# A change to a kernel

A Trainium2 kernel in Tile. Each change is traced through the code before it is run; then its result is given, and at the end why.

## The inputs

From the reference program:

~~~python
D_MODEL = 1024
BATCH = 1
SEQ = 1024
DEPTH = 2
N_MIXERS = 2
N_A_LAYERS = (DEPTH + 1) // 2
N_B_LAYERS = DEPTH // 2
CHUNK = 128
GATE_WIDTH = D_MODEL
GATE_GROUPS = 8
GATE_GROUP_DIM = GATE_WIDTH // GATE_GROUPS
WINDOW_DILATIONS = ((128, 1), (512, 4), (2048, 16))
N_DIL_GROUPS = len(WINDOW_DILATIONS)
ATT_HEADS = 8
HEAD_DIM = 64
ATT_WIDTH = ATT_HEADS * HEAD_DIM
N_BUCKETS = 32
MAX_EXACT = N_BUCKETS // 2
REL_MAX_DISTANCE = max(w for w, _ in WINDOW_DILATIONS)
D_FF = 4 * D_MODEL
EPS = 1e-6
NEG_INF = -1e30
kernel_name = "interleaved_gmlp_dilated_attention_trunk"
_drawn_inputs = setup_inputs
def setup_inputs(seed: int = 0) -> dict:
    key = jax.random.key(seed)
    ks = jax.random.split(key, 16)
    f32 = jnp.float32
    nrm = lambda k, shape, s: jax.random.normal(k, shape, f32) * s
    qkv_cols = 3 * N_DIL_GROUPS * ATT_HEADS * HEAD_DIM
    return {
        "x": jax.random.normal(ks[0], (BATCH, SEQ, D_MODEL), f32),
        "mix_norm_g": 1.0 + nrm(ks[1], (DEPTH, D_MODEL), 0.05),
        "mlp_norm_g": 1.0 + nrm(ks[2], (DEPTH, D_MODEL), 0.05),
        "final_norm_g": 1.0 + nrm(ks[3], (D_MODEL,), 0.05),
        "a_w_in": nrm(ks[4], (N_A_LAYERS, D_MODEL, 2 * GATE_WIDTH), D_MODEL ** -0.5),
        "a_ln_g": 1.0 + nrm(ks[5], (N_A_LAYERS, GATE_WIDTH), 0.05),
        "a_ln_b": nrm(ks[6], (N_A_LAYERS, GATE_WIDTH), 0.02),
        "a_w_s": nrm(ks[7], (N_A_LAYERS, GATE_GROUPS, CHUNK, CHUNK), CHUNK ** -0.5),
        "a_b_s": 1.0 + nrm(ks[8], (N_A_LAYERS, GATE_GROUPS, CHUNK), 0.1),
        "a_w_out": nrm(ks[9], (N_A_LAYERS, GATE_WIDTH, D_MODEL), GATE_WIDTH ** -0.5),
        "b_w_qkv": nrm(ks[10], (N_B_LAYERS, D_MODEL, qkv_cols), D_MODEL ** -0.5),
        "b_w_out": nrm(ks[11], (N_B_LAYERS, ATT_WIDTH, D_MODEL), ATT_WIDTH ** -0.5),
        "rel_bias": nrm(ks[12], (N_BUCKETS, N_DIL_GROUPS * ATT_HEADS), 0.5),
        "w_up": nrm(ks[13], (DEPTH, D_MODEL, D_FF), D_MODEL ** -0.5),
        "w_down": nrm(ks[14], (DEPTH, D_FF, D_MODEL), D_FF ** -0.5),
    }
def setup_inputs(seed=0):
    import zlib
    import numpy as np
    out = dict(_drawn_inputs(seed))
    spreads = {}
    factors = {'a_ln_g': 2.7, 'a_ln_b': 6.621}
    for name, (base, spread) in spreads.items():
        noise = np.random.default_rng([zlib.crc32(name.encode()), seed]).standard_normal(out[name].shape)
        drawn = base * np.exp(spread * noise) if base else spread * noise
        out[name] = __import__('jax').numpy.asarray(drawn.astype(out[name].dtype))
    for name, factor in factors.items():
        out[name] = (out[name] * factor).astype(out[name].dtype)
    return out
~~~

## The kernel

This version passes the check below. Parts that the changes do not touch are left out, as marked.

~~~python
from contextlib import ExitStack
import numpy as np
import concourse.bass as bass
import concourse.tile as tile
from concourse import mybir
from concourse._compat import with_exitstack
from concourse.masks import make_identity
F32 = mybir.dt.float32
F32R = mybir.dt.float32r
AF = mybir.ActivationFunctionType
ALU = mybir.AluOpType
PSUM = bass.MemoryType.PSUM
DRAM = bass.MemoryType.DRAM
P = 128
D = 1024
S = 1024
HALF = 512
KT = D // P
EPS = 1e-6
NEG = 1e30
BIG = 3.0e38
DIL = (1, 4, 16)
VEC = 384
def half(s):
    return slice(s * HALF, (s + 1) * HALF)
def blk(b, n=1):
    return slice(b * P, (b + n) * P)
class Event:
    def __init__(self):
        self.t = None
class Flow:
    def __init__(self):
        self.t, self.side = 0.0, []
    def add(self, gen, after=0.0):
        self.side.append([gen, (None, self.t + after)])
    def pe(self, ns):
        self.t += ns
    def ready(self, s):
        ev, at = s[1]
        if ev is None:
            return at
        return None if ev.t is None else ev.t + at
    def step(self, s):
        try:
            w = next(s[0])
            s[1] = (w[0], w[1]) if isinstance(w, tuple) else (None, self.t + w)
        except StopIteration:
            self.side.remove(s)
    def pump(self):
        while True:
            for s in self.side:
                at = self.ready(s)
                if at is not None and at <= self.t:
                    self.step(s)
                    break
            else:
                return
    def run(self, ns):
        self.t += ns
        self.pump()
    def until(self, there):
        while not there():
            at = [a for a in (self.ready(s) for s in self.side) if a is not None]
            self.t = max(self.t, min(at))
            self.pump()
    def drain(self):
        while self.side:
            at = [a for a in (self.ready(s) for s in self.side) if a is not None]
            self.t = max(self.t, min(at))
            self.pump()
ORDER = (1, 2, 0)
COL = 0.422
TRANSPOSE = 115.0
PRIO = 60
MMB = 3
NT = 11
LAT = dict(sum=2600.0, rms=2600.0, tile=1600.0, gate=8500.0, soft=4700.0, turn=4200.0, fe=1300.0, v=2000.0, qk=4000.0, merge=2600.0, out=700.0, fex=3.0, ve=1600.0)
@with_exitstack
def trunk(ctx: ExitStack, tc: tile.TileContext, xT, w_u, w_v, w_o, w_s, b_s, w_qkv, w_bo, rel,
          w_up, w_dn, w_dl, vecs, onehot, outT):
    nc = tc.nc
    flow = Flow()
    const = ctx.enter_context(tc.tile_pool(name="const", bufs=1))
    slots = ctx.enter_context(tc.tile_pool(name="slots", bufs=38))
    wpool = ctx.enter_context(tc.tile_pool(name="wpool", bufs=8))
    tpool = ctx.enter_context(tc.tile_pool(name="tpool", bufs=8))
    small = ctx.enter_context(tc.tile_pool(name="small", bufs=4))
    psm = ctx.enter_context(tc.tile_pool(name="psm", bufs=MMB, space=PSUM))
    psa = ctx.enter_context(tc.tile_pool(name="psa", bufs=8 - MMB, space=PSUM))
    dram = ctx.enter_context(tc.tile_pool(name="dram", bufs=2, space=DRAM))
    ctx.enter_context(tc.manual_schedule(engines={mybir.EngineType.PE}))
    def temp():
        return tpool.tile([P, HALF], F32, tag="t", name="t", bufs=NT)
    def spare():
        return tpool.tile([P, HALF], F32, tag="b", name="b", bufs=2)
    def rtemp():
        return tpool.tile([P, HALF], F32R, tag="t", name="tr", bufs=NT)
    def slot(shape=(P, S), dtype=F32, name="s"):
        return slots.tile(list(shape), dtype, tag="s", name=name)
    class Pair:
        def __init__(self, t):
            self.hi, self.lo = t[:, 0, :], t[:, 1, :]
        def split(self, src):
            n = src.shape[1]
            split(self.hi[:, 0:n], self.lo[:, 0:n], src)
            return self
        def both(self):
            return self.hi, self.lo
    def pair(name="y"):
        return Pair(slot((P, 2, HALF), F32R, name))
    def wpair(name="wp"):
        return Pair(wpool.tile([P, 2, HALF], F32R, tag="w", name=name))
    def raw():
        return tpool.tile([P, HALF], F32, tag="r", name="r", bufs=4)
    def load(src, t=None):
        src, n = src if isinstance(src, list) else [src], 0
        t = raw() if t is None else t
        for x in src:
            nc.sync.dma_start(t[:, n:n + x.shape[1]], x)
            n += x.shape[1]
        return t[:, 0:n]
    def mm_bank():
        return psm.tile([P, HALF], F32, tag="mm", name="mm")
    def at_bank():
        return psa.tile([P, HALF], F32, tag="at", name="at")
    def matmul(out, lhsT, rhs, passes=1, **kw):
        nc.tensor.matmul(out, lhsT, rhs, **kw)
        n = 1
        for d in rhs.shape[1:]:
            n *= d
        flow.pe(max(n, 64) * COL * passes)
    def transpose(out, src):
        nc.tensor.transpose(out, src, ident)
        flow.pe(TRANSPOSE)
    vec = const.tile([P, 7, KT], F32, name="vec")
    nc.scalar.dma_start(vec, vecs)
    ident = const.tile([P, P], F32, name="ident")
    make_identity(nc, ident)
    ones = const.tile([P, P], F32, name="ones")
    nc.vector.memset(ones, 1.0)
    scalars = small.tile([P, 2], F32, name="scalars", bufs=1)
# ... lines 142 to 145 left out
    def split(hi, lo, src):
        nc.scalar.activation(hi, src, AF.Copy)
        nc.vector.tensor_tensor(lo, src, hi.bitcast(F32), op=ALU.subtract)
    def weight(src, place=None):
        place = place or (lambda name: wpool.tile([P, D], F32R, tag="w", name=name))
        lo, hi = place("wlo"), place("whi")
        for i in range(2):
            split(hi[:, half(i)], lo[:, half(i)], load(src[:, half(i)]))
        return hi, lo
    def mm(bank, w, cols, x, ks=None):
        hi, lo = w
        n = len(cols)
        for k in range(n) if ks is None else ks:
            c = cols[k]
            flow.until(lambda: len(x) > k)
            matmul(bank, hi[:, c], x[k][0], start=(k == 0), stop=False)
            matmul(bank, hi[:, c], x[k][1], start=False, stop=False)
            matmul(bank, lo[:, c], x[k][0], start=False, stop=(k == n - 1))
            flow.pump()
    KCOLS = [blk(k) for k in range(KT)]
    def rsqrt(src, scale, out=None):
        n = src.shape[1]
        sd = small.tile([P, n], F32, tag="sd", name="sd")
        nc.scalar.activation(sd, src, AF.Sqrt, bias=eps, scale=scale)
        v = small.tile([P, n], F32, tag="rv", name="rv")
        nc.vector.tensor_scalar(v, src, scale, EPS, op0=ALU.mult, op1=ALU.add)
        r = small.tile([P, n], F32, tag="rr", name="rr")
        nc.vector.reciprocal(r, sd)
        a = small.tile([P, n], F32, tag="ra", name="ra")
        nc.vector.tensor_tensor(a, r, v, op=ALU.mult)
        nc.vector.scalar_tensor_tensor(a, a, -0.5, r, op0=ALU.mult, op1=ALU.mult)
        q = small.tile([P, n], F32, tag="rq", name="rq") if out is None else out
        nc.vector.scalar_tensor_tensor(q, a, 1.5, r, op0=ALU.add, op1=ALU.mult)
        return q
    class Square:
        def __init__(self, cols, two=False):
            self.cols, self.acc, self.two = cols, None, two
            self.n = cols.stop - cols.start
        def add(self, k):
            sq = temp()[:, 0:self.n]
            nc.scalar.activation(sq, h[k][:, self.cols], AF.Square)
            if k == 0:
                self.acc = sq
                self.parts = [sq]
            elif self.two and k in (1, KT - 1):
                self.parts.append(sq)
            elif self.two and k % 2:
                nc.vector.tensor_tensor(self.parts[1], self.parts[1], sq, op=ALU.add)
            elif k < KT - 1:
                nc.gpsimd.tensor_tensor(self.acc, self.acc, sq, op=ALU.add)
            elif self.n < HALF:
                self.parts.append(sq)
            else:
                nc.vector.tensor_tensor(self.acc, self.acc, sq, op=ALU.add)
        def rms(self, out=None):
            ps = at_bank()
            nb = self.n // P
            for b in range(nb):
                for i, x in enumerate(self.parts):
                    matmul(ps[:, b:b + 1], x[:, blk(b)], ones[:, 0:1], passes=2, start=(i == 0),
                           stop=(i == len(self.parts) - 1))
            with tc.high_priority(offset=PRIO):
                return rsqrt(ps[:, 0:nb], 1.0 / D, out)
    class Direct(Square):
        def __init__(self, cols):
            super().__init__(cols)
            self.parts, self.ps = [], [at_bank() for _ in range(self.n // P)]
        def add(self, k):
            sq = temp()[:, 0:self.n]
            nc.scalar.activation(sq, h[k][:, self.cols], AF.Square)
            self.parts.append(sq)
            if k > 1:
                self.sum(k - 2)
        def sum(self, k):
            for b, ps in enumerate(self.ps):
                matmul(ps[:, 0:1], self.parts[k][:, blk(b)], ones[:, 0:1], passes=2, start=k == 0, stop=k == KT - 1)
        def rms(self, out=None):
            for k in range(KT - 2, KT):
                self.sum(k)
            with tc.high_priority(offset=PRIO):
                v = temp()[:, 0:len(self.ps)]
                for b, ps in enumerate(self.ps):
                    nc.vector.tensor_copy(v[:, b:b + 1], ps[:, 0:1])
                return rsqrt(v, 1.0 / D, out)
    def spread(r):
        pb = at_bank()
        for b in range(r.shape[1]):
            transpose(pb[:, blk(b)], r[:, b:b + 1].to_broadcast([P, P]))
        return pb
    def normed(sq, gi, out):
        r = sq.rms()
        yield LAT["rms"]
        pb = spread(r)
        for k in range(KT):
            t = temp()
            nc.vector.scalar_tensor_tensor(t, h[k][:, sq.cols], vec[:, gi, k:k + 1], pb, op0=ALU.mult, op1=ALU.mult)
            hi, lo = pair().both()
            split(hi, lo, t)
            yield LAT["tile"]
            out.append((hi, lo))
    def start_norm(sq, gi):
        out = []
        flow.add(normed(sq, gi, out), LAT["sum"])
        return out
    def add_h(o, cols, ps):
        x = h[o][:, cols]
        nc.vector.tensor_tensor(x, x, ps, op=ALU.add)
    LAG = 3
    def lagged(n, load, w, cols, out, ys):
        lag = len(w)
        for s in range(2):
            b = [at_bank() if s or m >= MMB else mm_bank() for m in range(lag)]
            for k in range(len(cols)):
                for m in range(lag):
                    mm(b[m], w[m], cols, ys[s], (k,))
                    if k == len(cols) - 1:
                        out(m, s, b[m])
        for m in range(lag, n):
            both(load(m), cols, ys, lambda s, b: out(m, s, b))
    def both(w, cols, ys, out):
        for s in range(2):
            b = mm_bank()
            mm(b, w, cols, ys[s])
            out(s, b)
    SEVEN = (5, 6, 1, 7, 3, 2, 4)
    def three(bank, w, c, x, start, stop, own=slice(0, HALF), **kw):
        matmul(bank, w.hi[:, c], x.hi[:, own], start=start, stop=False, **kw)
        matmul(bank, w.hi[:, c], x.lo[:, own], start=False, stop=False, **kw)
        matmul(bank, w.lo[:, c], x.hi[:, own], start=False, stop=stop, **kw)
    def product(bank, w, xs, more=False):
        for k, x in enumerate(xs):
            three(bank, w, blk(k), x, not more and k == 0, k == len(xs) - 1, skip_group_check=True)
            flow.pump()
    def mixed():
        got = []
        def one():
            if not got:
                two = slot((P, 2, HALF), F32, "r2")
                got.extend([raw(), two[:, 1, :], raw(), two[:, 0, :]])
            return got.pop()
        return one
    class Weights:
        def __init__(self, src, own=None, place=None, late=(2, 5, 6, 7, 3)):
            self.own, self.place, self.late = own or raw, place or wpair, late
            self.w = {}
            self.r = {ij: load(src(*ij), self.own()) for ij in ((1, 0), (1, 1), (0, 0), (0, 1))}
        def __getitem__(self, p):
            return self.w[p]
        def split(self, p, src):
            self.w[p] = self.place().split(src)
# ... lines 296 to 310 left out
    FIRST = (3, 6, 2, 7, 5)
    def ahead(w):
        it = w.steps() if w else iter(())
        return lambda: next(it, None)
    def plain(src):
        w = {}
        for j in range(2):
            for i in range(2):
                w[i, j] = wpair().split(load(src(i, j)))
        return w
    def up(layer, q):
        return lambda i, j: w_up[layer, q, i, j]
    def classical(x, first, s, banks):
        for n, (j, k) in enumerate((j, k) for j in range(2) for k in range(4)):
            xs = x.blocks[j, s]
            flow.until(lambda: len(xs) > k)
            for t, b in enumerate(banks):
                three(b, first[t // 2][t % 2, j], blk(k), xs[k], n == 0, n == 7)
                flow.pump()
    class Terms:
        def __init__(self):
            self.blocks = {(j, s): [] for j in range(2) for s in range(2)}
            self.t = {1: self.blocks[0, 0], 2: self.blocks[1, 0], 3: self.blocks[1, 1], 4: [], 5: [], 6: [], 7: []}
            self.kept, self.formed = [], False
        def first(self, sq, gi):
            r = sq.rms()
            yield LAT["rms"]
            pb = spread(r)
            for k in range(KT):
                if k < 4:
                    self.kept.append(slot((P, 2, HALF), F32, "keep"))
                y = self.kept[k % 4][:, k // 4, :]
                nc.vector.scalar_tensor_tensor(y, h[k][:, sq.cols], vec[:, gi, k:k + 1], pb, op0=ALU.mult, op1=ALU.mult)
                x = pair().split(y)
                yield LAT["tile"]
                self.blocks[k // 4, 0].append(x)
                if k >= 4:
                    nc.gpsimd.tensor_tensor(y, y, self.kept[k % 4][:, 0, :], op=ALU.subtract)
        def second(self, sq, gi, then=None):
            r = sq.rms()
            yield 2 * LAT["rms"]
            pb = spread(r)
            raws = [slot((P, 2, HALF), F32, "raws") for _ in range(4)]
            for j in range(2):
                for k in range(4):
                    o, y = 4 * j + k, raws[k][:, j, :]
                    nc.vector.scalar_tensor_tensor(y, h[o][:, sq.cols], vec[:, gi, o:o + 1], pb, op0=ALU.mult, op1=ALU.mult)
                    x = pair().split(y)
                    yield LAT["tile"]
# ... lines 360 to 363 left out
            for k in range(5):
# ... lines 365 to 369 left out
                if k:
                    for p, t in zip((5, 6), sums[k - 1]):
                        self.t[p].append(pair(f"t{p}").split(t))
                yield LAT["tile"]
            for z, y in zip(raws, self.kept):
                nc.gpsimd.tensor_tensor(y[:, 0, :], z[:, 1, :], z[:, 0, :], op=ALU.subtract)
                nc.gpsimd.tensor_tensor(y[:, 1, :], y[:, 1, :], y[:, 0, :], op=ALU.subtract)
            self.formed = True
        def rest(self):
            flow.until(lambda: self.formed)
            for k, x in enumerate(self.kept):
                t3, t4 = x[:, 0, :], x[:, 1, :]
                if k == 3:
                    t4 = temp()
                    nc.gpsimd.tensor_copy(t4, x[:, 1, :])
                self.t[7].append(pair("t3").split(t3))
                self.t[4].append(pair("t4").split(t4))
    def start_terms(sq, s, gi, terms, *then):
        flow.add((terms.second if s else terms.first)(sq, gi, *then), (1 + s) * LAT["sum"])
    vg = {}
    wsh = slot((P, 8, P), F32R, "wsh")
    wsl = slot((P, 8, P), F32R, "wsl")
    rb = slot((P, 8, P), F32, "rb")
    rsb = slot(name="rsb")
    rs = const.tile([P, 8], F32, name="rs")
    ys = [[], []]
    sq = [Square(half(0)), Square(half(1))]
    def load_x(s, k):
        nc.sync.dma_start(h[k][:, half(s)], xT[k * P:(k + 1) * P, half(s)])
    def scaled(s, k):
        x, g = h[k][:, half(s)], vec[:, 0, k:k + 1]
        hi, lo = pair().both()
        if (s, k) == (0, 0):
            nc.vector.tensor_scalar(hi, x, g, None, op0=ALU.mult)
        else:
            nc.scalar.activation(hi, x, AF.Copy, scale=g)
        nc.vector.scalar_tensor_tensor(lo, x, g, hi.bitcast(F32), op0=ALU.mult, op1=ALU.subtract)
        ys[s].append((hi, lo))
        sq[s].add(k)
    def spread_rms(s):
        pb = spread(rs[:, 4 * s:4 * s + 4])
        nc.scalar.activation(rsb[:, half(s)], pb, AF.Copy)
        yield 0
    def gate_weights():
        for i in range(2):
            wsr = temp()
            w3 = wsr.rearrange("p (g t) -> p g t", g=4)
            nc.scalar.dma_start(w3, w_s[:, 4 * i:4 * i + 4, :])
            nc.gpsimd.affine_select(w3, w3, pattern=[[0, 4], [1, P]], compare_op=ALU.is_ge, fill=0.0,
                                    base=0, channel_multiplier=-1)
            split(wsh[:, 4 * i:4 * i + 4, :], wsl[:, 4 * i:4 * i + 4, :], w3)
            bs = temp()
            nc.scalar.dma_start(bs, b_s[:, i * HALF:(i + 1) * HALF].partition_broadcast(P))
            yield 6000
            ps = at_bank()
            matmul(ps, ones, wsr, passes=4, start=True, stop=True)
            for g in range(4):
                m = 4 * i + g
                nc.vector.scalar_tensor_tensor(rb[:, m, :], ps[:, blk(g)], vec[:, 6, m:m + 1],
                                               bs[:, blk(g)], op0=ALU.mult, op1=ALU.add)
    v_done = [Event() for _ in range(8)]
    gated = [Event() for _ in range(8)]
    def spatial():
        for n in range(8):
            yield v_done[n], 600
            v = vg[n]
            st = small.tile([P, 2, 6], F32, tag="bn", name="bn")
            for i in range(2):
                nc.vector.bn_stats(st[:, i, :], v[:, i * HALF:(i + 1) * HALF])
            mv = small.tile([P, 2], F32, tag="mv", name="mv")
            nc.vector.bn_aggr(mv, st.rearrange("p a b -> p (a b)"))
            r = rsqrt(mv[:, 1:2], 1.0)
            parts = []
            for i in range(2):
                t, hi, lo = temp(), rtemp(), rtemp()
                c = slice(i * HALF, (i + 1) * HALF)
                nc.vector.tensor_scalar(t, v[:, c], mv[:, 0:1], r, op0=ALU.subtract, op1=ALU.mult)
                split(hi, lo, t)
                parts.append((hi, lo))
            yield LAT["gate"]
            for i in range(2):
                hi, lo = parts[i]
                ps = at_bank()
                for g in range(4):
                    o, m = ps[:, blk(g)], 4 * i + g
                    matmul(o, hi[:, blk(g)], wsh[:, m, :], start=True, stop=False)
                    matmul(o, hi[:, blk(g)], wsl[:, m, :], start=False, stop=False)
                    matmul(o, lo[:, blk(g)], wsh[:, m, :], start=False, stop=True)
                for g in range(4):
                    m = 4 * i + g
                    nc.vector.scalar_tensor_tensor(v[:, blk(m)], ps[:, blk(g)], vec[:, 5, m:m + 1], rb[:, m, :],
                                                   op0=ALU.mult, op1=ALU.add)
                yield 500
            gated[n].t = flow.t
    def v_out(banks, chunks):
        for n in chunks:
            for f in range(2):
                if (n, f) in banks:
                    if n not in vg:
                        vg[n] = slot(name="vg")
                    nc.scalar.activation(vg[n][:, half(f)], banks.pop((n, f)), AF.Gelu, scale=rs[:, n:n + 1])
            v_done[n].t = v_done[n].t or flow.t
    for gi, chunks in enumerate(((0, 1, 2), (3, 4, 5), (6, 7))):
        banks = {}
        for k in range(KT):
            if gi == 0:
                load_x(0, k)
                if k >= 4:
                    load_x(1, 2 * k - 8)
                    load_x(1, 2 * k - 7)
            if gi == 0:
                scaled(0, k)
            w = weight(w_v[k])
            if gi == 0:
                if k == 1:
                    flow.add(gate_weights())
            if gi == 1:
                if k == 0:
                    flow.add(spatial())
                scaled(1, k)
            if k == 0:
                for i, n in enumerate(chunks):
                    for f in range(2):
                        banks[n, f] = mm_bank() if 2 * i + f >= 6 - MMB else at_bank()
            order = [(e, i, n, f) for i, n in enumerate(chunks) for f in range(2) for e in range(3)]
            if gi == 0 and k == 0:
                order.sort(key=lambda t: (t[0], t[3]))
            for e, i, n, f in order:
                x, c = ys[n // 4][k], blk(n % 4)
                matmul(banks[n, f], x[e == 1][:, c], w[e == 2][:, half(f)], start=(k == 0 and e == 0),
                       stop=(k == 7 and e == 2))
                if e == 2:
                    flow.pump()
                if k == 7 and e == 2 and f == 1:
                    if i == 0 and gi < 2:
                        sq[gi].rms(rs[:, 4 * gi:4 * gi + 4])
                        flow.add(spread_rms(gi), 4000)
                    else:
                        v_out(banks, chunks[:i + 1])
    def u_out(m, s, ps):
        t = temp()
        nc.vector.tensor_tensor(t, ps, rsb[:, half(s)], op=ALU.mult)
        nc.scalar.activation(t, t, AF.Gelu)
        for b in range(4):
            x = vg[4 * s + b][:, blk(m)]
            nc.vector.tensor_tensor(x, x, t[:, blk(b)], op=ALU.mult)
    def u_split(s):
        out = []
        for m in range(8):
            hi, lo = pair().both()
            for b in range(4):
                split(hi[:, blk(b)], lo[:, blk(b)], vg[4 * s + b][:, blk(m)])
            out.append((hi, lo))
        return out
    us = []
    for tiles in ((0, 1, 2), (3,), (4,), (5, 6, 7)):
        w = [weight(w_u[m]) for m in tiles]
        for s in range(2):
            for i, m in enumerate(tiles):
                b = mm_bank()
                mm(b, w[i], KCOLS, ys[s])
                flow.until(lambda: gated[4 * s + 3].t is not None)
                u_out(m, s, b)
            if tiles[-1] == 7:
                us.append(u_split(s))
    sq = [Square(half(0)), Square(half(1))]
    terms = Terms()
    for tiles in ((0, 1), (2,), (3,), (4, 5, 6, 7)):
        w = [weight(w_o[m]) for m in tiles]
        for s in range(2):
            for i, m in enumerate(tiles):
                b = mm_bank()
                mm(b, w[i], KCOLS, us[s])
                add_h(m, half(s), b)
                sq[s].add(m)
            if tiles[-1] == 7:
                start_terms(sq[s], s, 1, terms)
                if s == 0:
                    first = [plain(up(0, q)) for q in range(2)]
    hidden = {}
    def hidden_tile(k, what):
        if (k, what) not in hidden:
            hidden[k, what] = dram.tile([P, HALF], F32, tag=f"hid{k}_{what}", name=f"hid{k}_{what}", bufs=1)
        return hidden[k, what]
    def kept(k, terms):
        for what, t in terms.items():
            nc.sync.dma_start(hidden_tile(k, what), t)
    def squared(t, src=None):
        nc.scalar.activation(t, t if src is None else src, AF.Relu)
        nc.scalar.activation(t, t, AF.Square)
    def hidden_terms(q, c11, c21, c12, c22, t2, store=True):
        t3 = spare()
        nc.vector.tensor_tensor(t3, c22, c12, op=ALU.subtract)
        nc.vector.tensor_tensor(c12, c12, c11, op=ALU.subtract)
        if store:
            kept(q, {1: c11, 3: c22, 7: t3, 5: c12})
        nc.vector.tensor_tensor(t2, c22, c12, op=ALU.subtract)
        t4 = spare()
        nc.vector.tensor_tensor(t4, c21, t2, op=ALU.subtract)
        if store:
            kept(q, {2: c21, 6: t2, 4: t4})
        return {1: c11, 3: c22, 7: t3, 5: c12, 2: c21, 6: t2, 4: t4}
    def classical_terms(q):
        c11, c12, c22, c21 = (load(hidden_tile(q, what), temp()) for what in (1, (0, 1), 3, 2))
        t3, t4 = spare(), spare()
        tt = nc.vector.tensor_tensor
        tt(t3, c22, c12, op=ALU.subtract)
        tt(c12, c12, c11, op=ALU.subtract)
        tt(c11, c22, c12, op=ALU.subtract)
        tt(t4, c21, c11, op=ALU.subtract)
        kept(q, {7: t3, 5: c12, 6: c11, 4: t4})
    def mlp(layer, x, first, last):
        def up_weights(q):
            return Weights(up(layer, q), own=mixed() if q > 3 else None, **(dict(late=FIRST) if q == 2 else {}))
        tiles = [(q, i) for q in range(2) for i in range(2)]
        c = {}
        for s in range(2):
            banks = [at_bank() if (n < 2) == (s == 1) else mm_bank() for n in range(4)]
            if s == 0:
                banks = [mm_bank() if n < 3 else at_bank() for n in range(4)]
            classical(x, first, s, banks)
            for b, (q, i) in zip(banks, tiles):
                c[q, i, s] = temp()
                with tc.high_priority(offset=PRIO):
# ... lines 594 to 606 left out
            def first_sum(src):
                t = temp()
                with tc.high_priority(offset=PRIO):
                    nc.scalar.activation(t, src, AF.Copy)
                return t
            def plus(x, y, out=None):
                out = temp() if out is None else out
                with tc.high_priority(offset=PRIO):
                    nc.vector.tensor_tensor(out, x, y, op=ALU.add)
                return out
# ... lines 617 to 693 left out
    class Down:
        def __init__(self, layer):
            self.layer = layer
            self.order = [14, *range(14)]
            self.x = {k: {} for k in self.order}
            self.u = {}
            self.todo = [(t % 4, range(max(0, t - 3), min(t, 14) + 1)) for t in range(18)]
        def weights(self, t, **kw):
            a, ks = self.todo[t]
            runs = []
            for k in (self.order[i] for i in ks):
                if runs and k == runs[-1][1]:
                    runs[-1][1] += 1
                else:
                    runs.append([k, k + 1])
            return Weights(lambda i, j: [w_dn[self.layer, a, i, j][:, lo * P:hi * P] for lo, hi in runs], **kw)
        def take(self, k, src, which):
            for p in which:
                self.x[k][p] = pair("hx").split(src[p])
        def early(self, which):
            src = {}
            for n, p in enumerate(which):
                if n % 2 == 0:
                    two = slot((P, 2, HALF), F32, "hr")
                src[p] = load(hidden_tile(0, p), two[:, n % 2, :])
            self.take(0, src, which)
        def inputs(self, t, which):
            k = self.order[t] if t < 15 else 0
            if k:
                self.take(k, {p: load(hidden_tile(k, p), temp()) for p in which}, which)
# ... lines 724 to 731 left out
                def xs(p):
                    return [self.x[self.order[k]][p] for k in ks]
                def add(i, s, src, engine=nc.vector):
                    with tc.high_priority(offset=PRIO if engine is nc.vector else 0):
                        engine.tensor_tensor(hs[i, s], hs[i, s], src, op=ALU.add)
# ... lines 737 to 787 left out
        def ends(self, s):
            if s == 0:
                self.xe = {}
                self.we = [pair("we").split(load(w_dl[self.layer, a], temp())) for a in range(4)]
            for j in range(2):
                self.xe[j, s] = pair("xe").split(load(hidden_tile(15, (j, s)), temp()))
        def close(self, last):
            for cols, after in last:
                s, n = cols.start // HALF, cols.stop - cols.start
                own = slice(cols.start - s * HALF, cols.stop - s * HALF)
                sq = (Direct if n < HALF and cols.stop == S else Square)(cols)
                for o in range(8):
                    b = mm_bank()
# ... lines 801 to 807 left out
    tab = small.tile([33, 24], F32, name="tab", bufs=1)
    nc.vector.memset(tab[32:33, :], NEG)
    nc.scalar.dma_start(tab[0:32, :], rel)
    bvec = dram.tile([8, 3, VEC], F32, name="bvec", bufs=1)
    def bias_rows():
        for g in range(3):
            oh = temp()
            nc.scalar.dma_start(oh[0:33, 0:VEC], onehot[:, g, :])
            yield 12000
            ps = at_bank()
            matmul(ps[0:8, 0:VEC], tab[:, 8 * g:8 * g + 8], oh[0:33, 0:VEC], passes=4, start=True, stop=True)
            bv = temp()
            nc.vector.tensor_copy(bv[0:8, 0:VEC], ps[0:8, 0:VEC])
            nc.sync.dma_start(bvec[:, g, :], bv[0:8, 0:VEC])
    flow.add(bias_rows())
    units = [(hp, g) for hp in range(4) for g in ORDER]
    NU = len(units)
    def qkv(*tiles):
        at = [3 * (units[i][0] * 3 + units[i][1]) + m for i, m in tiles]
        return lambda i, j: w_qkv[at[i]][:, half(j)]
    xa = Terms()
    firsts = []
    hd = [dram.tile([P, S], F32, tag=f"hd{k}", name=f"hd{k}", bufs=1) for k in range(KT)]
    def spill():
        for k in range(KT):
            nc.sync.dma_start(hd[k], h[k])
    def begin_attention(sq):
        if not firsts:
            firsts.extend(plain(qkv(*t)) for t in (((0, 0), (0, 1)), ((0, 2), (1, 0))))
            start_terms(sq, 0, 2, xa)
        else:
            start_terms(sq, 1, 2, xa, spill)
    mlp(0, terms, first, [(half(s), begin_attention) for s in range(2)])
    def bias_tile(hp, g):
        off = bvec.offset + (2 * hp * 3 + g) * VEC
        rev = temp()
        w = 2 * P if g < 2 else P
        if g < 2:
            nc.sync.dma_start(rev.rearrange("p (a b) -> p a b", a=2),
                              bass.AP(tensor=bvec.tensor, offset=off, ap=[[1, P], [3 * VEC, 2], [1, 2 * P]]))
        else:
            nc.vector.memset(rev[:, 0:2 * P], NEG)
            for r in range(2):
                nc.sync.dma_start(
                    rev[64 * r:64 * r + 64, 0:2 * P].rearrange("p (a b) -> p a b", a=2)[:, :, 64 - 64 * r:128 - 64 * r],
                    bass.AP(tensor=bvec.tensor, offset=off + 64, ap=[[1, 64], [3 * VEC, 2], [1, 64]]))
        t = spare().rearrange("p (a b) -> p a b", a=2)
        src = rev[:, 0:2 * w]
        nc.vector.tensor_copy(t[:, :, 0:w], bass.AP(tensor=src.tensor, offset=src.offset + w - 1,
                                                    ap=[list(src.ap[0]), [w, 2], [-1, w]]))
        return t
    def permuted(t, s, g):
        d = DIL[g]
        if g == 0:
            return t[:, half(s)]
        n = HALF // d
        return t.rearrange("p (r q) -> p q r", r=d)[:, s * n:(s + 1) * n, :]
    def own(t, g):
        return t if g == 0 else t.rearrange("p (q r) -> p q r", r=DIL[g])
    class Unit:
        pass
    U = []
# ... lines 870 to 877 left out
    def place(g, kb):
        return (kb % 2, kb // 2) if g == 1 else (kb // 4, kb % 4)
    def v_side(i, src, part):
# ... lines 881 to 894 left out
        yield LAT["v"]
        if u.left == 0 and u.v.t is None:
            u.v.t = flow.t
    def put(dst, a, b):
        if b is None:
            nc.scalar.activation(dst, a, AF.Copy)
        else:
            nc.vector.tensor_tensor(dst, a, b, op=ALU.add)
# ... lines 903 to 923 left out
    def out_qk(i, m, s, a, b, over):
        u = U[i]
        if m not in u.tiles:
            if m == 1 and i > 0:
                flow.until(lambda: U[i - 1].scored.t is not None)
            u.tiles[m] = [slot((P, S), F32R, f"{'qk'[m]}{e}") for e in range(2)]
# ... lines 930 to 943 left out
    def out(tile, s, a, b=None, over=False):
        i, m = tile
        if m == 2:
            out_v(i, s, a, b)
        else:
            out_qk(i, m, s, a, b, over)
    def seven(w, x, more, put_out, begun=None, first=False):
        def one(p, bank=None):
            new = bank is None
            bank = mm_bank() if new else bank
            product(bank, w[p], x.t[p], p in (2, 3, 4) and not (first and p == 3))
            more()
            return bank
        def copied(src):
            t = temp()
            with tc.high_priority(offset=PRIO):
                nc.scalar.activation(t, src, AF.Copy)
            return t
        def plus(x, y, out=None):
            out = temp() if out is None else out
            with tc.high_priority(offset=PRIO):
                nc.vector.tensor_tensor(out, x, y, op=ALU.add)
            return out
# ... lines 967 to 995 left out
    def geometry(g, j):
        if g == 2:
            keys = [(2 * j, 1), (2 * j + 1, 1)]
        elif g == 1:
            keys = [(2 * j, 1), (2 * j, 2)]
        else:
            keys = [(2 * j - 1, 2) if j else (0, 1), (2 * j, 2)]
        at = [0, keys[0][1] * P]
        return keys, at, at[1] + keys[1][1] * P
    def scores(u, j):
        keys, at, width = geometry(u.g, j)
        sb = [at_bank(), at_bank()]
        for i in range(2):
            kc = blk(*keys[i])
            c = slice(at[i], at[i] + keys[i][1] * P)
            for a, b in ((0, 0), (0, 1), (1, 0)):
                for hd in range(2):
                    r = slice(64 * hd, 64 * hd + 64)
                    matmul(sb[hd][:, c], u.q[a][r, blk(2 * j + i)], u.k[b][r, kc],
                           start=(a == 0 and b == 0), stop=(a == 1))
        ps = []
        for hd in range(2):
# ... lines 1018 to 1028 left out
    def turned(u, j, ps, last=False):
        _, _, width = geometry(u.g, j)
        out = []
        for p in ps:
            pt = at_bank()
            for b in range(width // P):
                transpose(pt[:, blk(b)], p[:, blk(b)])
            ph, pl = pair("p").both() if last else (rtemp(), rtemp())
            with tc.high_priority(offset=PRIO):
                split(ph[:, :width], pl[:, :width], pt[:, :width])
            out.append((ph, pl))
        return out
    def values(u, j, pts):
# ... lines 1042 to 1047 left out
        for hd in range(2):
            lst = list(parts.items())
            for n, (kb, cs) in enumerate(lst):
                pc, oc, w = cs[0][0], hd * 2 * P + cs[0][1], len(cs) * P
                tv, at_ = place(u.g, kb)
                va = u.V[tv][:, at_, 2 * hd:2 * hd + 2, :]
                for e in range(2):
                    matmul(pv[:, oc:oc + w], va, pts[hd][e][:, pc:pc + w], start=(hd == 0 and n == 0 and e == 0),
                           stop=(n == len(lst) - 1 and e == 1), skip_group_check=True)
        for hd in range(2):
            r, x = slice(64 * hd, 64 * hd + 64), slice(64 - 64 * hd, 128 - 64 * hd)
# ... lines 1059 to 1062 left out
    def attention():
        seq = [(i, j) for i in range(NU) for j in range(4)]
        done = {}
        def begin(n):
            i, j = seq[n]
            u = U[i]
            if j == 0:
                u.st = small.tile([P, 8, 2, 2], F32, tag=f"st{u.g}", name=f"st{u.g}", bufs=2)
            done[n] = scores(u, j)
            if u.g == 0 and j % 2:
                flow.add(merge(u.hp, j // 2), LAT["soft"])
            if j == 3:
# ... lines 1075 to 1080 left out
        for n, (i, j) in enumerate(seq[:-4]):
# ... lines 1082 to 1085 left out
            if n + 1 < len(seq):
                nu = U[seq[n + 1][0]]
                if nu.qk.t is not None and nu.qk.t + LAT["qk"] <= flow.t:
                    ts = begin(n + 1)
            yield LAT["turn"]
# ... lines 1091 to 1096 left out
            if j == 3:
                u.pv.t = flow.t
            if u.g == 0 and j % 2:
                valued[u.hp, j // 2].t = flow.t
            if ts is None:
# ... lines 1102 to 1104 left out
        def pair(x):
            yield u.v, 0
            if x == 0:
                u.N = slot(name="N")
            for j in (2 * x, 2 * x + 1):
                values(u, j, pts[j])
            valued[u.hp, x].t = flow.t
# ... lines 1112 to 1122 left out
    def exchange(u):
        g = u.g
        sc = dram.tile([S, 4], F32, tag=f"sc{g}", name=f"sc{g}")
# ... lines 1126 to 1132 left out
        e = small.tile([P, 8, 2, 2], F32, tag=f"ex{g}", name=f"ex{g}", bufs=1)
# ... lines 1134 to 1136 left out
    def merge(hp, i):
# ... lines 1138 to 1142 left out
        mn = small.tile([P, 4, 2], F32, tag="mn", name="mn", bufs=2)
        nc.vector.tensor_tensor(mn, e[0][:, :, :, 0], e[1][:, :, :, 0], op=ALU.min)
        nc.vector.tensor_tensor(mn, mn, e[2][:, :, :, 0], op=ALU.min)
        f = small.tile([P, 3, 4, 2], F32, tag="f", name="f", bufs=2)
# ... lines 1147 to 1149 left out
        dn = small.tile([P, 4, 2], F32, tag="dn", name="dn", bufs=2)
        d2 = small.tile([P, 4, 2], F32, tag="d2", name="d2", bufs=2)
# ... lines 1152 to 1160 left out
        def factors(g):
            fe = temp()
            with tc.high_priority(offset=PRIO):
                nc.scalar.activation(fe.rearrange("p (b a c) -> p b a c", b=4, a=2),
                                     f[:, g, :, :, None].to_broadcast([P, 4, 2, 64]), AF.Copy)
            return fe
        def spread_factors(fe):
            pb = at_bank()
            for b in range(4):
                transpose(pb[:, blk(b)], fe[:, blk(b)])
            return pb
        rest = None
        fe_ns = LAT["fe"] * (1.0 if hp == 3 else LAT["fex"])
        for g in (1, 2):
            fe = factors(g)
            yield fe_ns
            pb = spread_factors(fe)
            t = temp()
            nc.vector.tensor_tensor(own(t, g), permuted(us_[g].N, i, g), own(pb, g), op=ALU.mult)
            if rest is None:
                rest = t
            else:
                nc.vector.tensor_tensor(rest, rest, t, op=ALU.add)
        fe = factors(0)
        yield fe_ns
        yield valued[hp, i], 0
        N = us_[0].N[:, half(i)]
        pb = spread_factors(fe)
        with tc.high_priority(offset=PRIO):
            nc.vector.tensor_tensor(N, N, pb, op=ALU.mult)
            nc.vector.tensor_tensor(N, N, rest, op=ALU.add)
        yield LAT["sum"]
        if hp < 3:
            if i == 0:
                kept_N[hp] = dram.tile([P, S], F32, tag=f"N{hp}", name=f"N{hp}", bufs=1)
            nc.sync.dma_start(kept_N[hp][:, half(i)], N)
        else:
            split_N(hp, i, N)
        merged[hp, i].t = flow.t
    outs = {}
    kept_N = {}
    def split_N(hp, i, N):
        hi, lo = pair("o").both()
        split(hi, lo, N)
        outs[hp, i] = (hi, lo)
    wbo = {}
    def proj_load(hp):
        if hp not in wbo:
            wbo[hp] = weight(w_bo[hp], lambda name: slot(dtype=F32R, name=name))
    def proj_mm(hp, i, m, b, start, stop):
        proj_load(hp)
        w, x = wbo[hp], outs[hp, i]
        matmul(b, w[0][:, blk(m)], x[0], start=start, stop=False)
        matmul(b, w[0][:, blk(m)], x[1], start=False, stop=False)
        matmul(b, w[1][:, blk(m)], x[0], start=False, stop=stop)
    def project_three(i, m):
        b = mm_bank()
        for hp in range(3):
            proj_mm(hp, i, m, b, hp == 0, hp == 2)
        with tc.high_priority(offset=PRIO):
            add_h(m, half(i), b)
        flow.pump()
    def project_last(i, rest):
        for m in range(8):
            b = mm_bank()
            for hp in range(3) if m in rest else ():
                proj_mm(hp, i, m, b, hp == 0, False)
            proj_mm(3, i, m, b, m not in rest, True)
            add_h(m, half(i), b)
            sq[i].add(m)
            flow.pump()
    def ahead_of_last():
        N = [slot(name="N") for _ in range(3)]
        for hp in range(3):
            nc.sync.dma_start(N[hp], kept_N[hp])
        yield 4000
        for hp in range(3):
            for i in range(2):
                split_N(hp, i, N[hp][:, half(i)])
                yield 900
            proj_load(hp)
            yield 900
        proj_load(3)
        for k in range(KT):
            h[k] = slot(name=f"h{k}")
            nc.sync.dma_start(h[k], hd[k])
    quads = [((1, 1), (1, 2))]
    for i in range(2, NU, 2):
        quads += [((i, 1), (i, 0)), ((i, 2), (i + 1, 0)), ((i + 1, 1), (i + 1, 2))]
    flow.add(attention())
    for s in range(2):
        banks = [at_bank() if (n < 2) == (s == 1) else mm_bank() for n in range(4)]
        if s == 0:
            banks = [mm_bank() if n < 3 else at_bank() for n in range(4)]
        classical(xa, firsts, s, banks)
        if s == 1:
            U[0].bias = bias_tile(U[0].hp, U[0].g)
        for b, tile in zip(banks, ((0, 0), (0, 1), (0, 2), (1, 0))):
            out(tile, s, b)
        if s == 0:
            w = Weights(qkv(*quads[0]), late=FIRST)
            for _ in w.steps():
                pass
    xa.rest()
    for n, two in enumerate(quads):
        wn = Weights(qkv(*quads[n + 1])) if n + 1 < len(quads) else None
        more = ahead(wn)
        more()
        for i, m in two:
            if m == 1:
                U[i].bias = bias_tile(U[i].hp, U[i].g)
        seven(w, xa, more, lambda i, *x: out(two[i], *x), None if wn else lambda: flow.add(ahead_of_last()), n == 0)
        w = wn
    half_done.t = flow.t
    sq = [Square(half(0), True), Square(half(1), True)]
    terms = Terms()
    for m in range(8):
        project_three(0, m)
    first = [plain(up(1, 0))]
    rest = list(range(8))
    while len(rest) > 4:
        project_three(1, rest.pop(0))
    for i in range(2):
        flow.until(lambda: (3, i) in outs)
        project_last(i, rest if i else ())
        start_terms(sq[i], i, 3, terms)
    first.append(plain(up(1, 1)))
    quarter = lambda i: slice(i * 256, (i + 1) * 256)
    def final(sq):
        n, far = HALF // sq.n, {}
        for k in {0: (1, 3, 5), 512: (0, 4), 768: (0,)}[sq.cols.start]:
            far[k] = temp().rearrange("p (k t) -> p k t", k=n)
            for i in range(n):
                nc.scalar.activation(far[k][:, i, :], h[k + i][:, sq.cols], AF.Copy, scale=vec[:, 4, k + i:k + i + 1])
        r = sq.rms()
        yield LAT["rms"]
        pb = spread(r)
        out = outT.rearrange("(k p) t -> p k t", p=P)
        pc = spare()[:, 0:sq.n] if far else None
        if far:
            nc.scalar.activation(pc, pb[:, 0:sq.n], AF.Copy)
        for k in range(0, KT, n):
            t = far[k] if k in far else temp().rearrange("p (k t) -> p k t", k=n)
            for i in range(n):
                if k in far:
                    nc.gpsimd.tensor_tensor(t[:, i, :], t[:, i, :], pc, op=ALU.mult)
                else:
                    nc.vector.scalar_tensor_tensor(t[:, i, :], h[k + i][:, sq.cols], vec[:, 4, k + i:k + i + 1],
                                                   pb[:, 0:sq.n], op0=ALU.mult, op1=ALU.mult)
            nc.sync.dma_start(out[:, k:k + n, sq.cols], t)
            yield LAT["out"]
    def finish(sq):
        flow.add(final(sq), LAT["sum"])
    mlp(1, terms, first, [(half(0), finish), (quarter(2), finish), (quarter(3), finish)])
    flow.drain()
def _bucket(d):
    n_buckets, exact, far = 32, 16, 2048
    nf = np.maximum(d, 1).astype(np.float32)
    large = exact + (np.log(nf / np.float32(exact)) / np.float32(np.log(far / exact))
                     * np.float32(n_buckets - exact)).astype(np.int32)
    return np.where(d < exact, d, np.minimum(large, n_buckets - 1))
def _onehot():
    e = np.zeros((33, 3, VEC), np.float32)
    rel = np.arange(VEC) - (P - 1)
    for g, d in enumerate(DIL):
        ok = (rel >= 0) & (rel <= P)
        row = np.where(ok, _bucket(np.clip(rel, 0, P) * d), 32)
        e[row, g, np.arange(VEC)] = np.where(ok, -1.0, 1.0)
    return e
def _stationary(w):
    k, m = w.shape
    return np.ascontiguousarray(w.reshape(k // P, P, m // P, P).transpose(2, 1, 0, 3).reshape(m // P, P, k))
def kernel(**inputs):
    import concourse.bacc as bacc
    from concourse.bass_utils import run_bass_kernel_spmd
    a = {n: np.asarray(v) for n, v in inputs.items()}
    col = lambda v: np.asarray(v).reshape(KT, P).T
    w_in = a["a_w_in"][0]
    qkv = a["b_w_qkv"][0].reshape(D, 3, 3, 4, P).transpose(0, 3, 2, 1, 4).reshape(D, 36 * P)
    up = a["w_up"].reshape(2, 2, 4, P, 2, 16, P).transpose(0, 5, 4, 1, 3, 2, 6).reshape(2, 16, 2, 2, P, HALF)
    dn = a["w_down"].reshape(2, 2, 16, P, 2, 4, P).transpose(0, 5, 4, 1, 3, 2, 6)
    arrays = {
        "xT": a["x"][0].T,
        "w_u": _stationary(w_in[:, :D]),
        "w_v": w_in[:, D:].reshape(KT, P, D),
        "w_o": _stationary(a["a_w_out"][0]),
        "w_s": a["a_w_s"][0].transpose(2, 0, 1),
        "b_s": a["a_b_s"][0].reshape(1, D),
# ... lines 1349 to 1361 left out
    for name, v in arrays.items():
        v = np.ascontiguousarray(v)
        maps[f"in_{name}"] = v
        args.append(nc.dram_tensor(f"in_{name}", v.shape, mybir.dt.from_np(v.dtype), kind="ExternalInput").ap())
    args.append(nc.dram_tensor("outT", (D, S), F32, kind="ExternalOutput").ap())
# ... lines 1367 to 1371 left out
~~~

## The check

Each version is built for the chip and then run in the instruction-level simulator with its race detector on. The run must end, and the outputs must be finite and agree with the reference within bounds. A version can fail by a data race, a semaphore race, a deadlock, NaN or inf, wrong values, a read of memory that it has not written, or a refusal by the build. The simulator fills memory that was never written with NaN and refuses most reads of bytes that still belong to an earlier tile. Tile gives a tile its slot at its first write; tiles of one tag take their slots in the order in which the code first writes them, while other ready work may be reordered; a deadlock over slots is found when the kernel is built. The race detector takes semaphore waits and drains, with what follows from them, as order. Queue order serves between TensorE's matmuls and transposes, except in the row-tile case below; on another engine it does not order a compute instruction's write after an earlier compute instruction's read, whatever the distance. It also counts as data races, when nothing orders them, two engines on one PSUM bank and 32-partition quadrant, reads included; two matmuls from different row tiles of one tiling mode into one bank and quadrant; and two Pool instructions in which different Q7 cores both read or both write the same 16 partitions, the cores being counted from each operand's start partition. A wait on an engine's compute instruction covers its earlier compute instructions. Most reads of SBUF or PSUM bytes last written under another tensor's name are refused, padding included.

## Change 1, to the kernel above

~~~diff
--- before.py
+++ after.py
@@ -474,16 +474,16 @@
         for k in range(KT):
             if gi == 0:
                 load_x(0, k)
-                if k >= 4:
-                    load_x(1, 2 * k - 8)
-                    load_x(1, 2 * k - 7)
             if gi == 0:
                 scaled(0, k)
             w = weight(w_v[k])
-            if gi == 0:
-                if k == 1:
-                    flow.add(gate_weights())
+            if gi == 0 and k == 7:
+                load_x(1, 0)
+                load_x(1, 1)
+                flow.add(gate_weights())
             if gi == 1:
+                if k < 6:
+                    load_x(1, k + 2)
                 if k == 0:
                     flow.add(spatial())
                 scaled(1, k)
@@ -1255,7 +1255,8 @@
         classical(xa, firsts, s, banks)
         if s == 1:
             U[0].bias = bias_tile(U[0].hp, U[0].g)
-        for b, tile in zip(banks, ((0, 0), (0, 1), (0, 2), (1, 0))):
+        outs_ = list(zip(banks, ((0, 0), (0, 1), (0, 2), (1, 0))))
+        for b, tile in outs_[2:] + outs_[:2] if s else outs_:
             out(tile, s, b)
         if s == 0:
             w = Weights(qkv(*quads[0]), late=FIRST)
~~~

### Trace

1. The diff, in order.
   - Hunk 1a: the second-half loads of `x` leave `gi == 0, k >= 4`. `load_x(1, 0)` and `load_x(1, 1)` go to `gi == 0, k == 7`; `load_x(1, k + 2)` goes to `gi == 1, k < 6`. Touches `h[k][:, half(1)]`.
   - Hunk 1b: `flow.add(gate_weights())` moves from `k == 1` to `k == 7` of group 0. Touches `wsh`, `wsl`, `rb`, tag "t", tag "at".
   - Hunk 2: for `s == 1` the four `out` calls run in the order (0,2), (1,0), (0,0), (0,1), on banks 2, 3, 0, 1. A new Python name `outs_` appears.

2. Loads against reads. `scaled(1, k)` reads `h[k][:, half(1)]` and is traced only when `gi == 1`.
   - k=0 and k=1: loaded at `gi == 0, k == 7`.
   - k=2: loaded at `gi == 1, k == 0`, two trips ahead.
   - k=5: loaded at k=3. k=7: loaded at k=5, the last trip with `k < 6`.
   
   All eight halves are loaded once, each before its reader in trace order, so Tile sees a read after write. The first write of each `h[k]` is still `load_x(0, k)`, and `h[0]` and `h[1]` have had theirs when `load_x(1, 0)` and `load_x(1, 1)` run.

3. Does anything in group 0 need `ys[1]`? The matmul uses `ys[n // 4][k]`; chunks 0, 1, 2 give `ys[0]`. In group 1, chunk 3 uses `ys[0]`, while 4 and 5 use `ys[1][k]`, appended by `scaled(1, k)` just above. The change does not move that.

4. The serious question: `spatial()` reads `wsh`, `wsl` and `rb`, which `gate_weights()` writes in two steps separated by `yield 6000`. Tile derives dependencies from trace order, so a read traced before its write would meet unwritten bytes. The order comes from `Flow` and can be computed.
   - One 512-column matmul is 512 × 0.422 = 216.064; three are 648.192. Time 0 is the `flow.add` at `gi == 0, k == 7`; no other side generator is visible then.
   - t=648.192, first pump: gate step i=0 traces its DMAs, `affine_select` and the split into `wsh[:, 0:4]`; next ready at 6648.192.
   - t=1296.384: `sq[0].rms` adds 4 × 64 × 0.422 × 2 = 216.064, giving 1512.448. `spread_rms(0)` is ready at 5512.448.
   - t=2808.832: `v_done[0]` and `v_done[1]` are set. t=4105.216: `v_done[2]` is set and group 0 ends.

5. Group 1, continued. `spatial` is added at 4105.216.
   - t=4753.408: it steps to `yield v_done[0], 600` (ready at 3408.832), steps again, computes the normalised parts, and yields 8500: ready at 13253.408.
   - t=5401.600: nothing is ready.
   - t=6049.792: `spread_rms` runs, four transposes cost 460, giving 6509.792.
   - t=7157.984: the gate step continues: ones matmul with 4 passes, 864.256, giving 8022.240. `rb[:, 0..3]` is written; then i=1 traces the split into `wsh[:, 4:8]`. Next ready at 14022.240.
   - Pumps go on to 9318.624 (end of k=0) and 13207.776 (end of k=1). Neither is ready.
   - t=13855.968 (k=2): spatial is ready, the gate is not. Spatial i=0 reads `wsh[:, 0..3]` and `rb[:, 0..3]`, both written. Twelve matmuls of 54.016 give 14504.160; `yield 500` makes it ready at 15004.160.

6. Next comes the tight point, i=1 of spatial, which reads `rb[:, 4..7]`. After each step `pump` rescans from the list head. At 14504.160 the gate (14022.240) is ready and spatial (15004.160) is not. The gate runs its second matmul and writes `rb[:, 4..7]`, reaching 15368.416. Only then does spatial i=1 run. The write precedes the read by about 500 ns of model time, and being decided by arithmetic in Python it is the same on every build. `wsh[:, 4..7]` was traced at 8022.240. The suspicion ends here.

7. Can tag "t" (`NT=11`) now fill up? With first writes in code order, a program-order count of live tiles bounds it. Around `spatial` n=0: `sq[1].acc` 1, gate `wsr` and `bs` 2, the spatial parts at most `hi, lo, t, hi, lo` = 5, so 8. During k=1 and k=2: 1 + 2 + 4 held parts + one rotating `sq` = 8. Gate i=1 allocates after i=0's pair has had its last reader. Eleven slots cover this, so no cycle follows.

8. Tag "at" has 5 banks. Group 1 holds three (2i+f = 0, 1, 2). The gate's `ps`, spatial's `ps` and the spread's `pb` are each read before the next is traced, so four are live, and `rms` likewise. Each gets its own bank while alive, which leaves no two live tiles sharing a bank.

9. Tag "s": `wsh`, `wsl` and `rb` get their slots later than before. The full group holds 8 `h` + 16 pairs + 3 + `rsb` + 8 `vg` = 36 of 38, unchanged at the peak.

10. Engine order around the moved work. `affine_select` on Pool now neighbours the `Square` adds of the second half on Pool. The Trainium skill warns that consecutive Pool instructions are no barrier between Q7 cores, but these touch different live tiles over all 128 partitions, each core staying on its own 16. Slot reuse is ordered by Tile's releases. The removed lines carried no explicit wait.

11. Hunk 2. `zip` pairs are only rotated, so bank 2 still goes with (0,2), bank 0 with (0,0), and so on. All four banks were completed by `classical`, whose last matmul for each has `n == 7`. `outs_` does not collide with `outs`, the dictionary used by `split_N`, nor with `us_`.

12. Does the rotation break creation of tiles? In `out_qk`, `if m not in u.tiles` is met at `s == 0`, in the old order; at `s == 1` they exist, and the `flow.until` for `m == 1 and i > 0` is not taken since (1,0) has m=0. `U[0].bias` is still set before the loop. The bodies of `out_v`, `v_side` and part of `out_qk` are left out; the visible `u.left == 0 and u.v.t is None` is a count, indifferent to which tile comes first. A temp held by `out_v` now sits beside two more `out_qk` calls; the unseen part prevents an exact count, and nothing printed shows overflow.

13. Weighing. No fault was found. The riskiest access is spatial i=1 on `rb[:, 4..7]`; the gate step, ready at 14022.240 and scanned at 14504.160 before spatial's 15004.160, closes it. What remains is the unseen bodies behind hunk 2. The version is expected to build, run and match.

Verdict before the run: it passes the check (chance of passing: 88 in 100).

### Result

The version passed the check.

## Why change 1 passed

A near version read memory that it had not written, or went out of bounds:

~~~text
RuntimeError: Attempt to read data for sbuf tensor rb_102 (id: 20) accessed memory that's uninitialized
~~~

From that version to this one:

~~~diff
--- before.py
+++ after.py
@@ -481,9 +481,9 @@
                 load_x(1, 0)
                 load_x(1, 1)
+                flow.add(gate_weights())
             if gi == 1:
                 if k < 6:
                     load_x(1, k + 2)
                 if k == 0:
-                    flow.add(gate_weights())
                     flow.add(spatial())
                 scaled(1, k)
~~~

The place that could most easily break is `rb`. `spatial` reads `rb[:, m, :]` while `gate_weights` writes it in two halves, and only the order in which `Flow` traces them puts each write first.

The line that keeps it right is `flow.add(gate_weights())` under `if gi == 0 and k == 7:`. With that trip as time 0, the gate starts at 648.192, writes `rb[:, 0..3]` by 8022.240 and is next ready at 14022.240. `spatial` reads that half in the pump at 13855.968. Then, at 14504.160, the gate is ready and `spatial` is not until 15004.160, so `rb[:, 4..7]` is traced before its reader.

The near version adds the gate beside `flow.add(spatial())`. The same arithmetic gives a gate start at 4753.408, the first half at 11911.392 and the next step not ready before 17911.392. `spatial` takes its second half in the pump at 15152.352. The message, uninitialized `rb_102`, fits; it names no half, but by these times only `rb[:, 4..7]` is read before it is written.

The deciding rule is in the message, that unwritten bytes are refused, and the order comes from `Flow` in the code. The loads of `x` are each traced before `scaled(1, k)`, and the rotated `zip` keeps each bank with its tile.

The trace in hindsight. The forecast was right. Step 6 decided it; its times and those of steps 4 and 5 recount correctly: 648.192, 8022.240, 14022.240, 14504.160, 15368.416.

Step 6 is false in "precedes the read by about 500 ns": the write is traced at 15368.416 and the reading instruction at 16016.608, so 648.192. The 500 is the gap between 14504.160 and 15004.160.

Step 10's "neighbours the `Square` adds of the second half" fits only the second `affine_select`; the first follows the first half's k=6 add.

Step 12 rested on left-out bodies of `out_v`, `v_side` and part of `out_qk`. Step 9's eight `h` slots rest on lines not printed. The pass settles both doubts for the simulator, chip not run.

To carry over. When a generator that fills a tile in several timed steps is started later, run the scheduler's clock for every step of writer and reader, because the first half can be in time while the last is not.
